# A change to a kernel

A Trainium2 kernel in Tile. Each change is traced through the code before it is run; then its result is given, and at the end why.

## The reference

~~~python
import math
import jax, jax.numpy as jnp
from jax import lax
import numpy as np
D_MODEL = 1024
BATCH = 1
SEQ = 512
DEPTH = 1
D_MIX = D_MODEL
D_SSM = D_MIX // 2
D_FNO = D_MIX - D_SSM
SSM_GROUP = 16
N_SSM_GROUPS = D_SSM // SSM_GROUP
SSM_STATE = 64
N_FOURIER_GROUPS = 4
FOURIER_GROUP = D_FNO // N_FOURIER_GROUPS
DT_MIN = 1e-3
DT_MAX = 1e-1
PEER_HEADS = 8
PEER_NKEYS = 128
PEER_EXPERTS = PEER_NKEYS * PEER_NKEYS
PEER_TOPK = 16
PEER_QDIM = 256
PEER_HALF = PEER_QDIM // 2
PEER_BLOCK = 128
RMS_EPS = 1e-6
kernel_name = "hybrid_s5_fnet_peer_encoder_block"
def rmsnorm(x, g):
    xf = x.astype(jnp.float32)
    y = xf * lax.rsqrt(jnp.mean(xf * xf, axis=-1, keepdims=True) + RMS_EPS)
    return (y * g.astype(jnp.float32)).astype(x.dtype)
def _ssm_combine(e_i, e_j):
    a_i, b_i = e_i
    a_j, b_j = e_j
    return a_j * a_i, a_j * b_i + b_j
def s5_scan(u, a_re, a_im, log_step, b_re, b_im, c_re, c_im, reverse):
    f32 = jnp.float32
    lam = lax.complex(a_re.astype(f32), a_im.astype(f32))
    step = jnp.exp(log_step.astype(f32))[:, None]
    lam_bar = jnp.exp(lam * step)
    b = lax.complex(b_re.astype(f32), b_im.astype(f32))
    b_bar = ((lam_bar - 1.0) / lam)[..., None] * b
    c = lax.complex(c_re.astype(f32), c_im.astype(f32))
    bu = jnp.einsum("gpc,bsgc->bsgp", b_bar, u.astype(jnp.complex64))
    a = jnp.broadcast_to(lam_bar, (1, u.shape[1]) + lam_bar.shape)
    _, states = lax.associative_scan(_ssm_combine, (a, bu), axis=1, reverse=reverse)
    return jnp.einsum("gcp,bsgp->bsgc", c, states).real
def token_mixer(h, w_in, ssm_a_re, ssm_a_im, ssm_log_step, ssm_b_re, ssm_b_im,
                ssm_c_re, ssm_c_im, ssm_d, w_glu, w_fourier, w_out):
    bsz, seq, _ = h.shape
    f32 = jnp.float32
    z = h @ w_in
    u = z[..., :D_SSM].astype(f32).reshape(bsz, seq, N_SSM_GROUPS, SSM_GROUP)
    y = (s5_scan(u, ssm_a_re[0], ssm_a_im[0], ssm_log_step[0], ssm_b_re[0], ssm_b_im[0],
                 ssm_c_re[0], ssm_c_im[0], reverse=False)
         + s5_scan(u, ssm_a_re[1], ssm_a_im[1], ssm_log_step[1], ssm_b_re[1], ssm_b_im[1],
                   ssm_c_re[1], ssm_c_im[1], reverse=True)
         + ssm_d.astype(f32) * u)
    y = jax.nn.gelu(y.reshape(bsz, seq, D_SSM), approximate=False)
    y_ssm = (y * jax.nn.sigmoid(y @ w_glu.astype(f32))).astype(h.dtype)
    f = z[..., D_SSM:].astype(f32).reshape(bsz, seq, N_FOURIER_GROUPS, FOURIER_GROUP)
    f = jnp.fft.fft2(f, axes=(1, 3), norm="ortho").real.astype(h.dtype)
    y_fno = jnp.einsum("bsgc,gcd->bsgd", f, w_fourier).reshape(bsz, seq, D_FNO)
    return jnp.concatenate([y_ssm, y_fno], axis=-1) @ w_out
def peer_ffn(h, w_query, sub_keys, expert_u, expert_v):
    bsz, seq, d = h.shape
    tokens = h.reshape(-1, PEER_BLOCK, d)
    def block(xb):
        t = xb.shape[0]
        q = (xb @ w_query).reshape(t, PEER_HEADS, 2, PEER_HALF)
        scores = jnp.einsum("thpd,hpkd->thpk", q, sub_keys).astype(jnp.float32)
        s_val, s_idx = lax.top_k(scores, PEER_TOPK)
        cand = s_val[:, :, 0, :, None] + s_val[:, :, 1, None, :]
        cand_idx = s_idx[:, :, 0, :, None] * PEER_NKEYS + s_idx[:, :, 1, None, :]
        n_cand = PEER_TOPK * PEER_TOPK
        top_val, top_pos = lax.top_k(cand.reshape(t, PEER_HEADS, n_cand), PEER_TOPK)
        expert_idx = jnp.take_along_axis(cand_idx.reshape(t, PEER_HEADS, n_cand), top_pos, axis=-1)
        gate = jax.nn.softmax(top_val, axis=-1)
        u_sel = expert_u[expert_idx]
        v_sel = expert_v[expert_idx]
        pre = jnp.einsum("thkd,td->thk", u_sel, xb).astype(jnp.float32)
        act = (jax.nn.gelu(pre, approximate=False) * gate).astype(xb.dtype)
        return jnp.einsum("thk,thkd->td", act, v_sel)
    return lax.map(block, tokens).reshape(bsz, seq, d)
def setup_inputs(seed: int = 0) -> dict:
    key = jax.random.key(seed)
    ks = jax.random.split(key, 20)
    nrm = jax.random.normal
    G, P, Cg = N_SSM_GROUPS, SSM_STATE, SSM_GROUP
    n_idx = jnp.arange(P, dtype=jnp.float32)
    x = nrm(ks[0], (BATCH, SEQ, D_MODEL), jnp.float32)
    norm1_g = 1.0 + 0.02 * nrm(ks[1], (DEPTH, D_MODEL), jnp.float32)
    w_in = nrm(ks[2], (DEPTH, D_MODEL, D_MIX), jnp.float32) * D_MODEL ** -0.5
    ssm_a_re = -0.5 + 0.01 * nrm(ks[3], (DEPTH, 2, G, P), jnp.float32)
    ssm_a_im = math.pi * n_idx + 0.01 * nrm(ks[4], (DEPTH, 2, G, P), jnp.float32)
    ssm_log_step = jax.random.uniform(ks[5], (DEPTH, 2, G), jnp.float32,
                                      math.log(DT_MIN), math.log(DT_MAX))
    b_scale = (2.0 * Cg) ** -0.5
    ssm_b_re = nrm(ks[6], (DEPTH, 2, G, P, Cg), jnp.float32) * b_scale
    ssm_b_im = nrm(ks[7], (DEPTH, 2, G, P, Cg), jnp.float32) * b_scale
    c_scale = P ** -0.5
    ssm_c_re = nrm(ks[8], (DEPTH, 2, G, Cg, P), jnp.float32) * c_scale
    ssm_c_im = nrm(ks[9], (DEPTH, 2, G, Cg, P), jnp.float32) * c_scale
    ssm_d = nrm(ks[10], (DEPTH, G, Cg), jnp.float32)
    w_glu = nrm(ks[11], (DEPTH, D_SSM, D_SSM), jnp.float32) * D_SSM ** -0.5
    w_fourier = nrm(ks[12], (DEPTH, N_FOURIER_GROUPS, FOURIER_GROUP, FOURIER_GROUP),
                    jnp.float32) * FOURIER_GROUP ** -0.5
    w_out = nrm(ks[13], (DEPTH, D_MIX, D_MODEL), jnp.float32) * D_MIX ** -0.5
    norm2_g = 1.0 + 0.02 * nrm(ks[14], (DEPTH, D_MODEL), jnp.float32)
    w_query = nrm(ks[15], (DEPTH, D_MODEL, PEER_HEADS * PEER_QDIM), jnp.float32) * D_MODEL ** -0.5
    sub_keys = nrm(ks[16], (DEPTH, PEER_HEADS, 2, PEER_NKEYS, PEER_HALF), jnp.float32) * PEER_HALF ** -0.5
    expert_u = nrm(ks[17], (DEPTH, PEER_EXPERTS, D_MODEL), jnp.float32) * D_MODEL ** -0.5
    expert_v = nrm(ks[18], (DEPTH, PEER_EXPERTS, D_MODEL), jnp.float32) * PEER_HEADS ** -0.5
    final_g = 1.0 + 0.02 * nrm(ks[19], (D_MODEL,), jnp.float32)
    return {"x": x, "norm1_g": norm1_g, "w_in": w_in, "ssm_a_re": ssm_a_re,
            "ssm_a_im": ssm_a_im, "ssm_log_step": ssm_log_step, "ssm_b_re": ssm_b_re,
            "ssm_b_im": ssm_b_im, "ssm_c_re": ssm_c_re, "ssm_c_im": ssm_c_im,
            "ssm_d": ssm_d, "w_glu": w_glu, "w_fourier": w_fourier, "w_out": w_out,
            "norm2_g": norm2_g, "w_query": w_query, "sub_keys": sub_keys,
            "expert_u": expert_u, "expert_v": expert_v, "final_g": final_g}
def reference(x, norm1_g, w_in, ssm_a_re, ssm_a_im, ssm_log_step, ssm_b_re, ssm_b_im,
              ssm_c_re, ssm_c_im, ssm_d, w_glu, w_fourier, w_out, norm2_g, w_query,
              sub_keys, expert_u, expert_v, final_g):
    for layer in range(DEPTH):
        h = rmsnorm(x, norm1_g[layer])
        x = x + token_mixer(h, w_in[layer], ssm_a_re[layer], ssm_a_im[layer],
                            ssm_log_step[layer], ssm_b_re[layer], ssm_b_im[layer],
                            ssm_c_re[layer], ssm_c_im[layer], ssm_d[layer], w_glu[layer],
                            w_fourier[layer], w_out[layer])
        h = rmsnorm(x, norm2_g[layer])
        x = x + peer_ffn(h, w_query[layer], sub_keys[layer], expert_u[layer], expert_v[layer])
    return rmsnorm(x, final_g)
_drawn_inputs = setup_inputs
def setup_inputs(seed=0):
    import zlib
    import numpy as np
    out = dict(_drawn_inputs(seed))
    spreads = {}
    factors = {'norm1_g': 2.806,
     'ssm_a_re': 64.0,
     'final_g': 8.041,
     'ssm_b_re': 2.685,
     'ssm_b_im': 2.727,
     'ssm_c_re': 2.715,
     'ssm_c_im': 2.677,
     'norm2_g': 4.136}
    for name, (base, spread) in spreads.items():
        noise = np.random.default_rng([zlib.crc32(name.encode()), seed]).standard_normal(out[name].shape)
        drawn = base * np.exp(spread * noise) if base else spread * noise
        out[name] = __import__('jax').numpy.asarray(drawn.astype(out[name].dtype))
    for name, factor in factors.items():
        out[name] = (out[name] * factor).astype(out[name].dtype)
    return out
~~~

## The kernel

This version passes the check below. Parts that the changes do not touch are left out, as marked.

~~~python
import math
from contextlib import ExitStack
import numpy as np
import concourse.bass as bass
import concourse.tile as tile
from concourse import mybir
from concourse.masks import make_identity
FT = mybir.dt.float32
FR = mybir.dt.float32r
I32 = mybir.dt.int32
U32 = mybir.dt.uint32
AF = mybir.ActivationFunctionType
OP = mybir.AluOpType
AX = mybir.AxisListType
S, D = 512, 1024
NT = S // 128
KD = D // 128
NGRP, PST, CG = 32, 64, 16
TC = 8
NCH = S // TC
HEADS, TOPK = 8, 16
# ... lines 22 to 24 left out
NDENSE = 3
# ... lines 26 to 29 left out
NROW, AHEAD = 8, 5
# ... lines 31 to 38 left out
def bc(ap, shape):
    return ap.to_broadcast(shape)
def build(ctx, tc, A, dbg=None, stop=None):
    nc = tc.nc
    ve, se, ge, te = nc.vector, nc.scalar, nc.gpsimd, nc.tensor
    consts = ctx.enter_context(tc.tile_pool(name="consts", bufs=1))
    keep = ctx.enter_context(tc.tile_pool(name="keep", bufs=1))
    blk = ctx.enter_context(tc.tile_pool(name="blk", bufs=2))
    psum = ctx.enter_context(tc.tile_pool(name="psum", bufs=2, space=bass.MemoryType.PSUM))
    dram = ctx.enter_context(tc.tile_pool(name="dram", bufs=1, space=bass.MemoryType.DRAM))
    def bank(tag, bufs):
        return psum.tile([128, 512], FT, tag=tag, bufs=bufs, name=tag)
    def acc_bank():
        return bank("acc", 4)
    def mm_bank():
        return bank("mm", 2)
# ... lines 55 to 57 left out
        te.matmul(ps, lhsT=ah, rhs=bh, start=first, stop=False)
        te.matmul(ps, lhsT=ah, rhs=bl, start=False, stop=False)
        te.matmul(ps, lhsT=al, rhs=bh, start=False, stop=last)
    pace = [None]
    def split(raw, shape, hi, lo, eng=None):
# ... lines 63 to 68 left out
    ident = consts.tile([128, 128], FT, name="ident")
    make_identity(nc, ident)
    eps = consts.tile([128, 1], FT, name="eps")
# ... lines 72 to 75 left out
    ov = A["out"].rearrange("(k j) d -> j k d", j=TC)
    def load_x(pool):
        x = [pool.tile([128, D], FT, name=f"x{i}") for i in range(NT)]
        for i in range(NT):
# ... lines 80 to 82 left out
    def rstd_of(ss):
        r = keep.tile([128, 1], FT, tag="rstd", bufs=4, name="rstd")
        se.activation(r, ss, AF.Sqrt, bias=eps, scale=1.0 / D)
        ve.reciprocal(r, r)
        return r
    def sumsq(xt):
        ss = keep.tile([128, 1], FT, tag="ss", bufs=4, name="ss")
        scr = blk.tile([128, D], mybir.dt.bfloat16, tag="scr", bufs=1, name="scr")
        se.activation(scr, xt, AF.Square, accum_out=ss)
        return ss
    def row(pool, name, tag=None, bufs=1):
        t = pool.tile([128, D], FT, name=name, tag=tag or name, bufs=bufs)
        nc.sync.dma_start(t, bass.AP(tensor=A[name].tensor, offset=A[name].offset, ap=[[0, 128], [1, D]]))
        return t
    def normed(xt, out, g):
        r = rstd_of(sumsq(xt))
        ve.scalar_tensor_tensor(out, xt, r, g, op0=OP.mult, op1=OP.mult)
    def turned_parts(t, hi, lo, i, bank=misc_bank):
        cs = slice(i * 128, (i + 1) * 128)
        pss = []
        for k in range(0, KD, 4):
            ps = bank()
            for a in range(4):
                te.transpose(ps[:, a * 128:(a + 1) * 128], t[:, (k + a) * 128:(k + a + 1) * 128], ident)
            pss.append(ps[:, :].rearrange("p (k t) -> p k t", k=4))
        for k, src in zip(range(0, KD, 4), pss):
            se.activation(hi[:, k:k + 4, cs], src, AF.Copy)
            ve.tensor_tensor(lo[:, k:k + 4, cs], src, hi[:, k:k + 4, cs].bitcast(FT), OP.subtract)
    left = ExitStack()
    ygp = left.enter_context(tc.tile_pool(name="ygp", bufs=1))
    fpl = left.enter_context(tc.tile_pool(name="fT", bufs=1))
    s5 = ExitStack()
    sc = s5.enter_context(tc.tile_pool(name="s5c", bufs=1, side="right"))
# ... lines 116 to 128 stand in the diff
    kd = dram.tile([8, CG, 4, (2 * TC - 1) * CG], FT, name="kd")
    def load(pool, name, shape, src=None, queue=None):
        t = pool.tile(shape, FT, name=name)
# ... lines 132 to 138 stand in the diff
    def w_parts(raw, eng=None):
        h, l = (blk.tile([128, 1024], FR, tag=t, bufs=2, name=t) for t in ("whi", "wlo"))
        split(raw, None, h, l, eng)
        return [t.rearrange("p (k c) -> p k c", k=KD) for t in (h, l)]
    def zT(ps, w, ts=slice(0, S)):
        h, l = w
        for k in range(KD):
            mm3(ps[:, ts], h[:, k], l[:, k], hTh[:, k, ts], hTl[:, k, ts], k == 0, k == KD - 1)
    def z_ssm(q, ps):
        se.activation(zc[q], ps, AF.Copy)
        nc.scalar.dma_start(zd[q].rearrange("j r k -> r j k"), zc[q].rearrange("r (j k) -> r j k", j=TC)[:, ::-1])
    def cmul(pool, ore, oim, ar, ai, br, bi, shape, conj_b=False, neg_im=False, eng=None):
        e = eng or ve
        t1, t2 = (pool.tile(shape, FT, tag=f"{'gm' if eng else 'cm'}{c}", name=f"cm{c}") for c in (1, 2))
        e.tensor_tensor(t1, ar, br, OP.mult)
        e.tensor_tensor(ore, ai, bi, OP.mult)
        e.tensor_tensor(ore, t1, ore, OP.add if conj_b else OP.subtract)
        e.tensor_tensor(t2, ai, br, OP.mult)
        e.tensor_tensor(oim, ar, bi, OP.mult)
        if neg_im:
            flat = (lambda t: t.rearrange("p g n c -> p (g n c)")) if len(shape) == 4 else (lambda t: t)
            ve.scalar_tensor_tensor(flat(oim), flat(t2), -1.0, flat(oim), op0=OP.mult, op1=OP.subtract)
        else:
# ... lines 162 to 172 stand in the diff
            nc.sync.dma_start(xt[h * 64:(h + 1) * 64], xv[2 * i + h])
        return xt
    xt = [load_tile(0)]
    g1 = row(sw, "norm1_g", tag="winT", bufs=2)
    xt.append(load_tile(1))
    raws = [w_raw(0)]
    xt.append(load_tile(2))
    raws.append(w_raw(1))
    xt.append(load_tile(3))
    G = NGRP
    step = sp.tile([128, G], FT, name="step")
    se.activation(step, lst, AF.Exp)
    dre = sp.tile([128, G], FT, name="dre")
    ve.tensor_tensor(dre, are, step, OP.mult)
    NA = 7
    ang = sp.tile([128, NA, G], FT, name="ang")
    ve.tensor_tensor(ang[:, 0], aim, step, OP.mult)
    for m in range(6):
        ve.tensor_scalar(ang[:, 1 + m], ang[:, 0], float(TC * 2 ** m), None, op0=OP.mult)
    rnd = sp.tile([128, NA, G], FT, name="rnd")
    ve.tensor_scalar(rnd, ang, 1.0 / (2 * math.pi), MAGIC, op0=OP.mult, op1=OP.add)
    ve.tensor_scalar(rnd, rnd, MAGIC, None, op0=OP.subtract)
    for c in (C1, C2, C3):
        ve.scalar_tensor_tensor(ang, rnd, -c, ang, op0=OP.mult, op1=OP.add)
    ve.tensor_scalar(ang, ang, PI_LO, -PI_LO, op0=OP.min, op1=OP.max)
    r1 = sp.tile([128, G], FT, name="r1")
    se.activation(r1, dre, AF.Exp)
    r8 = sc.tile([128, G], FT, name="r8")
    se.activation(r8, dre, AF.Exp, scale=float(TC))
    csn = sp.tile([128, 2, NA, G], FT, name="csn")
    cang = sp.tile([128, NA, G], FT, name="cang")
    ve.scalar_tensor_tensor(cang, ang, -1.0, ang, op0=OP.mult, op1=OP.max)
# ... lines 205 to 218 stand in the diff
    cim = load(sp, "ssm_c_im", [128, NGRP, CG])
# ... lines 220 to 273 stand in the diff
    for m in range(6):
        for c in range(2):
            ge.tensor_copy(rot[:, c, :, 2 ** m], csn[:, c, 1 + m])
    def turns(m, gs, eng):
        n = 2 ** m
# ... lines 279 to 302 stand in the diff
        shp = [128, GQ, TC + 1, CG]
        pvq = pv[:, :, :, gs].rearrange("p c n g -> p c g n")
        cmul(sw, v[:, 0], v[:, 1], bc(ck[:, 0, gs, None, :], shp), bc(ck[:, 1, gs, None, :], shp),
             bc(pvq[:, 0, :, :, None], shp), bc(pvq[:, 1, :, :, None], shp), shp, neg_im=True)
        bb = bbs[n % 2]
        for c, t in ((0, bre), (1, bim)):
            se.activation(bb[0:64, c, :, 0:16], t[0:64, gs], AF.Copy)
            se.activation(bb[64:128, c, :, 32:48], t[64:128, gs], AF.Copy)
        win = sw.tile([128, 2, GQ, TC, CG], FT, name="win")
        shp = [128, GQ, TC, CG]
        piq = pi[:, :, :, gs].rearrange("p c n g -> p c g n")
# ... lines 314 to 322 stand in the diff
            ps = mm_bank()
            for a in range(2):
                o = ps[:48, a * 256:a * 256 + (TC + 1) * CG]
                for c in range(2):
                    te.matmul(o, lhsT=bb[:, c, a2 + a], rhs=v[:, c, a2 + a].rearrange("p n c -> p (n c)"),
                              start=c == 0, stop=c == 1)
# ... lines 329 to 357 stand in the diff
        for g in range(GQ):
# ... lines 359 to 364 stand in the diff
        ve.memset(btv[:, :, :, 0:1], 0.0)
        cmul(sw, btv[:, 0, :, 1:], btv[:, 1, :, 1:], bv[:, 0], bv[:, 1], rot[:, 0, gs], rot[:, 1, gs], shp, conj_b=True)
        st = sw.tile([128, 2, GQ * W], FT, name="st")
        for c in range(2):
            ve.tensor_tensor_scan(st[:, c], rc.rearrange("p g w -> p (g w)"), bt[:, c], 0.0, OP.mult, OP.add)
        stv = st.rearrange("p c (g w) -> p c g w", w=W)[:, :, :, :NCH]
        sx = sw.tile([128, 2, GQ, NCH], FT, name="sx", bufs=2)
        rq = [rot[:, c, gs] for c in range(2)]
        ta, tb = (sw.tile(shp, FT, tag=f"cm{c}", name=f"cm{c}") for c in (1, 2))
        for c, oper in ((0, OP.subtract), (1, OP.add)):
            ve.tensor_tensor(ta, stv[:, c], rq[0], OP.mult)
# ... lines 376 to 384 stand in the diff
            te.matmul(o, lhsT=toep[:, g], rhs=u[:, g], start=True, stop=False)
            for c in range(2):
                te.matmul(o, lhsT=v[:, c, g, 1:].rearrange("p n c -> p (n c)"), rhs=sx[:, c, g], start=False, stop=c == 1)
# ... lines 388 to 406 stand in the diff
        ash = fp.tile([128, 4, 2, 128], FR, tag="ash", name="ash")
        asl = fp.tile([128, 4, 2, 128], FR, tag="asl", name="asl")
        for c in range(2):
            ps = acc_bank()
            te.matmul(ps, lhsT=dch[:, c * 128:(c + 1) * 128], rhs=wf.rearrange("q g d -> q (g d)"), start=True, stop=True)
            psv = ps[:, :].rearrange("p (g d) -> p g d", g=4)
            se.activation(ash[:, :, c], psv, AF.Copy)
            ve.tensor_tensor(asl[:, :, c], psv, ash[:, :, c].bitcast(FT), OP.subtract)
        fstate["a"] = ash, asl
# ... lines 416 to 422 stand in the diff
            split(raw, None, h, l, ge)
            tab.append((h, l))
    def columns(i):
        ash, asl = fstate["a"]
        pqh = fp.tile([128, 4, 2, 128], FR, tag="pqh", name="pqh")
        pql = fp.tile([128, 4, 2, 128], FR, tag="pql", name="pql")
        for a2 in range(2):
            ps = mm_bank()
            for a in range(2):
                g = 2 * a2 + a
                cs = slice(i * 128, (i + 1) * 128)
                mm3(ps[:, a * 256:(a + 1) * 256], fT[g][0][:, cs], fT[g][1][:, cs],
                    ash[:, g].rearrange("p c d -> p (c d)"), asl[:, g].rearrange("p c d -> p (c d)"), True, True)
            dh, dl = (t[:, 2 * a2:2 * a2 + 2].rearrange("p g c d -> p (g c d)") for t in (pqh, pql))
            se.activation(dh, ps, AF.Copy)
            ve.tensor_tensor(dl, ps, dh.bitcast(FT), OP.subtract)
        fstate["pq"] = pqh, pql
    def rows(i):
        tab, (pqh, pql) = fstate["tab"], fstate["pq"]
        if i == 0:
            fstate["acc"] = [acc_bank() for _ in range(4)]
        fac = fstate["acc"]
# ... lines 445 to 466 stand in the diff
        split(raw, None, h, l, ge)
        wg.append((h, l))
    def glu_input(k, eng=None):
        h = gp.tile([128, S], FR, name=f"ygh{k}")
        l = gp.tile([128, S], FR, name=f"ygl{k}")
# ... lines 472 to 493 stand in the diff
        h, l = ((pool or blk).tile([128, 1024], FR, tag=t, bufs=4 if pool else 2, name=t) for t in ("whi", "wlo"))
# ... lines 495 to 501 stand in the diff
    fac = fstate["acc"]
    ga = [mm_bank(), mm_bank()]
    def glu(cs, ks):
        for c in cs:
            for k in ks:
                o = slice(c * 128, (c + 1) * 128)
                mm3(ga[c], wg[k][0][:, o], wg[k][1][:, o], yp[k][0], yp[k][1], k == 0, k == 3)
    glu((0, 1), range(3))
    states_out(7)
    s5.close()
    hpool = ctx.enter_context(tc.tile_pool(name="hpool", bufs=1, side="right"))
    h2h = hpool.tile([128, KD, S], FR, name="h2h")
# ... lines 514 to 520 stand in the diff
        h = fpl.tile([128, S], FR, tag=f"fTh{g}", name="mfh")
        l = fpl.tile([128, S], FR, tag=f"fTl{g}", name="mfl")
        se.activation(h, fac[g], AF.Copy)
        ve.tensor_tensor(l, fac[g], h.bitcast(FT), OP.subtract)
        mix[4 + g] = (h, l)
    wr = {k: wo_raw(k) for k in (6, 7)}
    x = load_x(hpool)
    g2 = row(ms, "norm2_g")
    wo[6] = wo_parts(wr[6], ve, ms)
    wo[7] = wo_parts(wr[7], ge, ms)
    wr = {k: wo_raw(k) for k in (0, 1)}
    def wo_part(i, k, first, last):
        cs = slice(i * 128, (i + 1) * 128)
        for f in range(2):
            fs = slice(f * 512, (f + 1) * 512)
            mm3(po[i][f], mix[k][0][:, cs], mix[k][1][:, cs], wo[k][0][:, fs], wo[k][1][:, fs], first, last)
    po = {i: [acc_bank() for _ in range(2)] for i in range(2)}
    states_end(7, fp, "ash")
    glu_input(3)
    sg = [fp.tile([128, 2, S], FT, tag=t, name="sg") for t in ("ash", "asl")]
    se.activation(sg[0][:, 0, 0:1], eps, AF.Sigmoid)
# ... lines 542 to 545 left out
    mg = [tuple(fp.tile([128, S], FR, tag=f"tb{p}{c}", name="mg") for p in "hl") for c in range(2)]
    mg2 = [fp.tile([128, 2, S], FR, tag=f"pq{p}", name="mg") for p in "hl"]
    mg += [tuple(t[:, c] for t in mg2) for c in range(2)]
    for c in range(4):
        se.activation(sg[c // 2][:, c % 2], ga[c], AF.Sigmoid)
    wo[0] = wo_parts(wr[0], ge, ms)
    wo[1] = wo_parts(wr[1], ge, ms)
    wr = {k: wo_raw(k) for k in (2, 3)}
    for c in range(4):
        ve.tensor_tensor(sg[c // 2][:, c % 2], sg[c // 2][:, c % 2], yg[c], OP.mult)
        mix[c] = mg[c]
        split(sg[c // 2][:, c % 2], None, *mix[c])
    for i, new in ((2, mm_bank), (3, misc_bank)):
        po[i] = [new() for _ in range(2)]
# ... lines 560 to 562 left out
    wo[2] = wo_parts(wr[2], ge, ms)
# ... lines 564 to 568 left out
    xn = {}
    gpool = None
    seq = [("q", c) for c in range(16)] + [("u", b) for b in KEPT]
    PA = len(seq)
    for b in range(128):
        seq.append(("v", b))
        if b + 3 in FRESH:
            seq.append(("u", b + 3))
    N = len(seq)
    st = {}
    vpool = None
    acc = None
# ... lines 581 to 588 stand in the diff
        ts = slice(n * TD // 4, (n + 1) * TD // 4)
        nc.sync.dma_start(st["g", g][:, ts], gd[g, :, ts])
    def load(p):
        kind, b = seq[p]
        st["raw", p] = raw = block_tile(p, "raw", FT)
        if kind == "v":
            nc.sync.dma_start(raw, A["expert_v"][b * 128:(b + 1) * 128])
            if b not in FRESH:
                st["p", b] = pt = vpool.tile([128, TD], FT, tag="pre", bufs=5, name="pre")
                nc.sync.dma_start(pt, pre_d[KEPT.index(b)])
            if b == 0:
                for n in range(4):
                    load_gates(0, n)
            elif 2 <= b % IG <= 5 and b // IG + 1 < 128 // IG:
                load_gates(b // IG + 1, b % IG - 2)
            return
        src = A["w_query"][:, b * 128:(b + 1) * 128].rearrange("(k p) c -> p k c", p=128) if kind == "q" else A["expert_uT"][b]
        nc.sync.dma_start(raw.rearrange("p (k c) -> p k c", k=KD), src)
    def parts(p):
        h, l = block_tile(p, "whi", FR), block_tile(p, "wlo", FR)
        split(st.pop(("raw", p)), None, h, l, ve if seq[p][0] == "v" else ge)
        st["hl", p] = h, l
    def gated(p):
        b = seq[p][1]
        pt, gb = st.pop(("p", b)), st["g", b // IG]
        ve.tensor_tensor(pt, pt, gb[:, :, b % IG], OP.mult)
# ... lines 615 to 618 left out
    def product(p):
# ... lines 620 to 622 left out
        h, l = st.pop(("hl", p))
        if kind == "v":
            ah, al = st.pop(("a", b))
            for i in range(NDENSE):
                cs = slice(i * 128, (i + 1) * 128)
# ... lines 628 to 631 left out
        n = S if kind == "q" else TD
        h, l = (t.rearrange("p (k c) -> p k c", k=KD) for t in (h, l))
        st["ps", p] = ps = mm_bank()
        for k in range(KD):
            mm3(ps[:, :n], h[:, k], l[:, k], h2h[:, k, :n], h2l[:, k, :n], k == 0, k == KD - 1)
    def early(ps):
        yield
        for p in ps:
            st["ps", p] = mm_bank()
        for n in range(2):
            ts = slice(n * 256, (n + 1) * 256)
# ... lines 643 to 646 left out
            yield
    def after(p):
        kind, b = seq[p]
        if kind == "q":
            st["qT", b] = qT = topk.tile([128, S], FT, tag="qT", bufs=2, name="qT")
            se.activation(qT, st.pop(("ps", p)), AF.Copy)
        elif kind == "u":
            pt = (vpool or gpool).tile([128, TD], FT, tag="pre", bufs=5 if vpool else 2, name="pre")
            se.activation(pt, st.pop(("ps", p))[:, :TD], AF.Gelu)
# ... lines 656 to 659 left out
    def added(i):
        for f in range(2):
            fs = slice(f * 512, (f + 1) * 512)
            ve.tensor_tensor(x[i][:, fs], po[i][f], x[i][:, fs], OP.add)
    load(0)
    load(1)
    ahead = early((0, 1))
    for i in range(NT):
        for k in range(4):
            wo_part(i, k, False, k == 3)
# ... lines 670 to 676 stand in the diff
            parts(1)
    next(ahead)
    turned_parts(xn[NT - 2], h2h, h2l, NT - 2, acc_bank)
    next(ahead)
    turned_parts(xn[NT - 1], h2h, h2l, NT - 1, acc_bank)
    next(ahead)
    left.close()
    for i in range(NT):
# ... lines 685 to 687 left out
    gpool = ctx.enter_context(tc.tile_pool(name="gpool", bufs=2))
    tk = ExitStack()
    topk = tk.enter_context(tc.tile_pool(name="topk", bufs=1))
    iota = topk.tile([128, 128], FT, name="iota")
    nc.sync.dma_start(iota, bass.AP(tensor=A["iota"].tensor, offset=A["iota"].offset, ap=[[0, 128], [1, 128]]))
# ... lines 693 to 696 left out
    val = [topk.tile([128, 16, TOPK], FT, name=f"val{i}") for i in range(NT)]
    ix = [topk.tile([128, 16, TOPK], U32, name=f"ix{i}") for i in range(NT)]
    tiles = [*range(NDENSE, NT), *range(NDENSE)]
    def best(rows):
        for k in (slice(0, 8), slice(8, 16)):
            for out, pos, src in rows:
                ve.max(out[:, k], src)
            for out, pos, src in rows:
                ve.max_index(pos[:, k], out[:, k], src)
            if k.start == 0:
                for out, pos, src in rows:
                    ve.match_replace(src, out[:, k], src, NEG)
    sel, gat, turned = {}, {}, {}
    now, due = [0], []
    def later(steps, emit):
        due.append((now[0] + steps, emit))
    def choose(i):
# ... lines 714 to 720 left out
        for dst, src in ((cand, vv), (cide, iv)):
# ... lines 722 to 734 left out
        shp = [128, HEADS, TOPK]
# ... lines 736 to 750 left out
        gs_ = topk.tile([128, HEADS], FT, tag="gs", name="gs")
# ... lines 752 to 774 left out
        ps = misc_bank()
# ... lines 776 to 794 left out
        ps = acc_bank()
# ... lines 796 to 823 left out
    def gathered(i):
        ei, gt = gat[i]
        pr = keep.tile([128, 128], FT, name="pr")
        rows = {}
# ... lines 828 to 831 left out
        def fetch(n):
            if n < len(order):
                table, m = order[n]
                rows[n] = row = gpool.tile([128, D], FT, tag="row", bufs=NROW, name="row")
# ... lines 836 to 914 left out
    nc.sync.dma_start(gf, bass.AP(tensor=A["final_g"].tensor, offset=A["final_g"].offset, ap=[[0, 128], [1, D]]))
# ... lines 916 to 921 left out
        ve.scalar_tensor_tensor(x[i], x[i], r, gf, op0=OP.mult, op1=OP.mult)
# ... lines 923 to 961 left out
def kernel(**inputs):
# ... lines 963 to 966 left out
    A = {n: nc.dram_tensor(f"in_{n}_dram", v.shape, mybir.dt.from_np(v.dtype), kind="ExternalInput").ap()
         for n, v in arr.items()}
    A["out"] = nc.dram_tensor("out_0_dram", [S, D], FT, kind="ExternalOutput").ap()
# ... lines 970 to 973 left out
~~~

## The check

Each version is built for the chip and then run in the instruction-level simulator with its race detector on. The run must end, and the outputs must be finite and agree with the reference within bounds. A version can fail by a data race, a semaphore race, a deadlock, NaN or inf, wrong values, a read of memory that it has not written, or a refusal by the build. The simulator fills memory that was never written with NaN and refuses most reads of bytes that still belong to an earlier tile. Tile gives a tile its slot at its first write; tiles of one tag take their slots in the order in which the code first writes them, while other ready work may be reordered; a deadlock over slots is found when the kernel is built.

## Change 1, to the kernel above

~~~diff
--- before.py
+++ after.py
@@ -116,13 +116,13 @@
     sw = s5.enter_context(tc.tile_pool(name="s5w", bufs=1, side="right"))
     pro = ExitStack()
     sp = pro.enter_context(tc.tile_pool(name="pro", bufs=1))
-    start = ExitStack()
-    start.enter_context(tc.manual_schedule())
+    ctx.enter_context(tc.manual_schedule())
     hs_ = ExitStack()
     hp = hs_.enter_context(tc.tile_pool(name="hT", bufs=1, side="right"))
     hTh = hp.tile([128, KD, S], FR, name="hTh")
     hTl = hp.tile([128, KD, S], FR, name="hTl")
-    zc = [ygp.tile([128, S], FT, name=f"zc{q}") for q in range(4)]
+    zpair = [ygp.tile([128, 2, S], FT, tag=f"z{q}", name=f"zc{q}") for q in range(2)]
+    zc = [zpair[q // 2][:, q % 2] for q in range(4)]
     yg = zc
     zd = dram.tile([4, TC, 128, NCH], FT, name="zd")
     yd = dram.tile([4, 128, 8, NCH], FT, name="yd")
@@ -132,7 +132,7 @@
         (queue or nc.sync).dma_start(t, A[name] if src is None else src)
         return t
     def w_raw(c):
-        raw = blk.tile([128, 1024], FT, tag="raw", bufs=2, name="raw")
+        raw = blk.tile([128, 1024], FT, tag="raw", bufs=3, name="raw")
         nc.sync.dma_start(raw.rearrange("p (k c) -> p k c", k=KD),
                           A["w_in"][:, c * 128:(c + 1) * 128].rearrange("(k p) c -> p k c", p=128))
         return raw
@@ -162,11 +162,13 @@
             e.tensor_tensor(oim, t2, oim, OP.subtract if conj_b else OP.add)
     lst = sp.tile([128, NGRP], FT, name="lst")
     ls = A["ssm_log_step"]
+    warm = consts.tile([128, 1], FT, name="warm")
+    se.activation(warm, eps, AF.Exp)
     for d in range(2):
-        nc.gpsimd.dma_start(lst[d * 64:(d + 1) * 64],
+        nc.scalar.dma_start(lst[d * 64:(d + 1) * 64],
                             bass.AP(tensor=ls.tensor, offset=ls.offset + d * NGRP, ap=[[0, 64], [1, NGRP]]))
-    aim = load(sp, "ssm_a_im", [128, NGRP], queue=nc.gpsimd)
-    are = load(sp, "ssm_a_re", [128, NGRP], queue=nc.gpsimd)
+    aim = load(sp, "ssm_a_im", [128, NGRP], queue=nc.scalar)
+    are = load(sp, "ssm_a_re", [128, NGRP], queue=nc.scalar)
     def load_tile(i):
         xt = sw.tile([128, D], FT, tag="v", bufs=3, name="xt") if i < 3 else sw.tile([128, D], FT, tag="win", name="xt")
         for h in range(2):
@@ -205,14 +207,6 @@
     ve.tensor_scalar(cang, cang, -1.0, math.pi / 2, op0=OP.mult, op1=OP.add)
     se.activation(csn[:, 1], ang, AF.Sin)
     se.activation(csn[:, 0], cang, AF.Sin)
-    zp = [acc_bank() for _ in range(4)]
-    w = []
-    for i in range(NT):
-        normed(xt[i], xt[i], g1)
-        if i < 2:
-            w.append(w_parts(raws[i], ge))
-        if i:
-            turned_parts(xt[i - 1], hTh, hTl, i - 1)
     bre = load(sc, "ssm_b_re", [128, NGRP, CG])
     bim = load(sc, "ssm_b_im", [128, NGRP, CG])
     cre = load(sp, "ssm_c_re", [128, NGRP, CG])
@@ -220,54 +214,6 @@
     raws += [w_raw(2), w_raw(3)]
     wf = load(sc, "w_fourier", [128, 4, 128], A["w_fourier"].rearrange("g q d -> q g d"))
     dch = load(sc, "dft_c", [128, 256])
-    for q in range(2):
-        zT(zp[q], w[q], slice(0, 256))
-    turned_parts(xt[3], hTh, hTl, 3)
-    for q in range(4):
-        if q < 2:
-            zT(zp[q], w[q], slice(256, 512))
-            w.append(w_parts(raws[q + 2]))
-        else:
-            zT(zp[q], w[q])
-        z_ssm(q, zp[q])
-    start.close()
-    pw = sp.tile([128, 2, TC + 1, G], FT, name="pw")
-    ve.memset(pw[:, 0, 0], 1.0)
-    ve.memset(pw[:, 1, 0], 0.0)
-    ve.tensor_tensor(pw[:, 0, 1], r1, csn[:, 0, 0], OP.mult)
-    ve.tensor_tensor(pw[:, 1, 1], r1, csn[:, 1, 0], OP.mult)
-    n = 1
-    while n < TC:
-        shp = [128, n, G]
-        cmul(sw, pw[:, 0, n + 1:2 * n + 1], pw[:, 1, n + 1:2 * n + 1], pw[:, 0, 1:n + 1], pw[:, 1, 1:n + 1],
-             bc(pw[:, 0, n:n + 1], shp), bc(pw[:, 1, n:n + 1], shp), shp)
-        n *= 2
-    kap = sp.tile([128, 2, G], FT, name="kap")
-    num = sp.tile([128, G], FT, name="num")
-    ve.tensor_scalar(num, pw[:, 0, 1], -1.0, None, op0=OP.add)
-    cmul(sw, kap[:, 0], kap[:, 1], num, pw[:, 1, 1], are, aim, [128, G], conj_b=True)
-    den = sp.tile([128, G], FT, name="den")
-    den2 = sp.tile([128, G], FT, name="den2")
-    ve.tensor_tensor(den, are, are, OP.mult)
-    ve.tensor_tensor(den2, aim, aim, OP.mult)
-    ve.tensor_tensor(den, den, den2, OP.add)
-    ve.reciprocal(den, den)
-    ve.tensor_tensor(kap, kap, bc(den[:, None, :], [128, 2, G]), OP.mult)
-    ck = sc.tile([128, 2, G, CG], FT, name="ck")
-    shp = [128, G, CG]
-    cmul(sw, ck[:, 0], ck[:, 1], cre, cim, bc(kap[:, 0, :, None], shp), bc(kap[:, 1, :, None], shp), shp)
-    pv = sc.tile([128, 2, TC + 1, G], FT, name="pv")
-    pe_ = sp.tile([128, 2, TC + 1, G], FT, name="pe_")
-    pi = sc.tile([128, 2, TC, G], FT, name="pi")
-    ve.tensor_copy(pv[0:64], pw[0:64])
-    for c in range(2):
-        ve.tensor_copy(pv[64:128, c], pw[64:128, c, ::-1])
-    shp = [128, TC + 1, G]
-    cmul(sw, pe_[:, 0], pe_[:, 1], pw[:, 0], pw[:, 1],
-         bc(csn[:, 0, 1:2], shp), bc(csn[:, 1, 1:2], shp), shp, conj_b=True)
-    for c in range(2):
-        ve.tensor_copy(pi[0:64, c], pe_[0:64, c, 0:TC])
-        ve.tensor_copy(pi[64:128, c], pe_[64:128, c, TC:0:-1])
     rot = sc.tile([128, 2, G, NCH], FT, name="rot")
     ve.memset(rot[:, 0, :, 0:1], 1.0)
     ve.memset(rot[:, 1, :, 0:1], 0.0)
@@ -279,24 +225,82 @@
         shp = [128, gs.stop - gs.start, n - 1]
         cmul(sw, rot[:, 0, gs, n + 1:2 * n], rot[:, 1, gs, n + 1:2 * n], rot[:, 0, gs, 1:n], rot[:, 1, gs, 1:n],
              bc(rot[:, 0, gs, n:n + 1], shp), bc(rot[:, 1, gs, n:n + 1], shp), shp, eng=eng)
-    for m in range(1, 5):
-        turns(m, slice(0, G), ge)
+    ck = sc.tile([128, 2, G, CG], FT, name="ck")
+    pv = sc.tile([128, 2, TC + 1, G], FT, name="pv")
+    pi = sc.tile([128, 2, TC, G], FT, name="pi")
+    def powers():
+        pw = sp.tile([128, 2, TC + 1, G], FT, name="pw")
+        ve.memset(pw[:, 0, 0], 1.0)
+        ve.memset(pw[:, 1, 0], 0.0)
+        ve.tensor_tensor(pw[:, 0, 1], r1, csn[:, 0, 0], OP.mult)
+        ve.tensor_tensor(pw[:, 1, 1], r1, csn[:, 1, 0], OP.mult)
+        n = 1
+        while n < TC:
+            shp = [128, n, G]
+            cmul(sw, pw[:, 0, n + 1:2 * n + 1], pw[:, 1, n + 1:2 * n + 1], pw[:, 0, 1:n + 1], pw[:, 1, 1:n + 1],
+                 bc(pw[:, 0, n:n + 1], shp), bc(pw[:, 1, n:n + 1], shp), shp)
+            n *= 2
+            yield
+        yield
+        kap = sp.tile([128, 2, G], FT, name="kap")
+        num = sp.tile([128, G], FT, name="num")
+        ve.tensor_scalar(num, pw[:, 0, 1], -1.0, None, op0=OP.add)
+        cmul(sw, kap[:, 0], kap[:, 1], num, pw[:, 1, 1], are, aim, [128, G], conj_b=True)
+        den = sp.tile([128, G], FT, name="den")
+        den2 = sp.tile([128, G], FT, name="den2")
+        ve.tensor_tensor(den, are, are, OP.mult)
+        ve.tensor_tensor(den2, aim, aim, OP.mult)
+        ve.tensor_tensor(den, den, den2, OP.add)
+        ve.reciprocal(den, den)
+        ve.tensor_tensor(kap, kap, bc(den[:, None, :], [128, 2, G]), OP.mult)
+        yield
+        shp = [128, G, CG]
+        cmul(sw, ck[:, 0], ck[:, 1], cre, cim, bc(kap[:, 0, :, None], shp), bc(kap[:, 1, :, None], shp), shp)
+        yield
+        pe_ = sp.tile([128, 2, TC + 1, G], FT, name="pe_")
+        ve.tensor_copy(pv[0:64], pw[0:64])
+        for c in range(2):
+            ve.tensor_copy(pv[64:128, c], pw[64:128, c, ::-1])
+        yield
+        shp = [128, TC + 1, G]
+        cmul(sw, pe_[:, 0], pe_[:, 1], pw[:, 0], pw[:, 1],
+             bc(csn[:, 0, 1:2], shp), bc(csn[:, 1, 1:2], shp), shp, conj_b=True)
+        for c in range(2):
+            ve.tensor_copy(pi[0:64, c], pe_[0:64, c, 0:TC])
+            ve.tensor_copy(pi[64:128, c], pe_[64:128, c, TC:0:-1])
+    powers = powers()
+    GQ = 4
+    W = NCH + 1
+    bbs = [sw.tile([128, 2, GQ, 48], FT, name=f"bb{n}") for n in range(2)]
+    for t in bbs:
+        ge.memset(t, 0.0)
+    zp = [acc_bank() for _ in range(4)]
+    w = []
+    for i in range(NT):
+        normed(xt[i], xt[i], g1)
+        if i < 2:
+            w.append(w_parts(raws[i], ge))
+            turns(2 * i + 1, slice(0, G), ge)
+            turns(2 * i + 2, slice(0, G), ge)
+        if i:
+            turned_parts(xt[i - 1], hTh, hTl, i - 1)
+        next(powers)
+    for q in range(2):
+        zT(zp[q], w[q], slice(0, 256))
+    turned_parts(xt[3], hTh, hTl, 3)
+    for _ in powers:
+        pass
     pro.close()
     fT = []
-    def z_fourier(g):
+    def z_fourier(g, w):
         ps = acc_bank()
-        zT(ps, w_parts(w_raw(4 + g)))
+        zT(ps, w)
         h = fpl.tile([128, S], FR, tag=f"fTh{g}", name="fTh")
         l = fpl.tile([128, S], FR, tag=f"fTl{g}", name="fTl")
         se.activation(h, ps, AF.Copy)
         ve.tensor_tensor(l, ps, h.bitcast(FT), OP.subtract)
         fT.append((h, l))
-    GQ = 4
-    W = NCH + 1
-    bbs = [sw.tile([128, 2, GQ, 48], FT, name=f"bb{n}") for n in range(2)]
-    for t in bbs:
-        ge.memset(t, 0.0)
-    s5w, s5u = {}, {}
+    s5w, s5u, s5x = {}, {}, {}
     def weights(n):
         gs = slice(n * GQ, (n + 1) * GQ)
         v = sw.tile([128, 2, GQ, TC + 1, CG], FT, name="v", bufs=3)
@@ -314,9 +318,17 @@
         cmul(sw, win[:, 0], win[:, 1], bc(bre[:, gs, None, :], shp), bc(bim[:, gs, None, :], shp),
              bc(piq[:, 0, :, :, None], shp), bc(piq[:, 1, :, :, None], shp), shp, eng=ge)
         turns(5, gs, ge)
-        rc = sw.tile([128, GQ, W], FT, name="rc", bufs=2)
-        ge.tensor_copy(rc, bc(r8[:, gs, None], [128, GQ, W]))
-        ge.memset(rc[:, :, 0:1], 0.0)
+        s5w[n] = v, win
+    def kernels(n):
+        gs = slice(n * GQ, (n + 1) * GQ)
+        v, win = s5w[n]
+        bb = bbs[n % 2]
+        winT = sw.tile([128, 2, GQ, 128], FT, name="winT", bufs=2)
+        for c in range(2):
+            ps = mm_bank()
+            for a in range(GQ):
+                te.transpose(ps[:, a * 128:(a + 1) * 128], win[:, c, a].rearrange("p n c -> p (n c)"), ident)
+            se.activation(winT[:, c].rearrange("p g n -> p (g n)"), ps, AF.Copy)
         kf = sw.tile([48, GQ, (TC + 1) * CG], FT, name="kf")
         kb0 = sw.tile([16, GQ, CG], FT, name="kb0")
         for a2 in range(0, GQ, 2):
@@ -329,29 +341,27 @@
             pv2 = ps[:, :].rearrange("p (a n) -> p a n", a=2)
             se.activation(kf[:, a2:a2 + 2], pv2[:48, :, 0:(TC + 1) * CG], AF.Copy)
             se.activation(kb0[:, a2:a2 + 2], pv2[32:48, :, TC * CG:(TC + 1) * CG], AF.Copy)
+        rc = sw.tile([128, GQ, W], FT, name="rc", bufs=2)
+        se.activation(rc, bc(r8[:, gs, None], [128, GQ, W]), AF.Copy)
+        ge.memset(rc[:, :, 0:1], 0.0)
         ve.tensor_tensor(kf[0:16, :, 0:CG], kf[0:16, :, 0:CG], kb0, OP.add)
-        nc.scalar.dma_start(kd[n, :, :, (TC - 1) * CG:], kf[0:16, :, 0:TC * CG])
-        nc.scalar.dma_start(kd[n, :, :, 0:(TC - 1) * CG], kf[32:48, :, CG:TC * CG])
-        winT = sw.tile([128, 2, GQ, 128], FT, name="winT", bufs=2)
-        for c in range(2):
-            ps = mm_bank()
-            for a in range(GQ):
-                te.transpose(ps[:, a * 128:(a + 1) * 128], win[:, c, a].rearrange("p n c -> p (n c)"), ident)
-            se.activation(winT[:, c].rearrange("p g n -> p (g n)"), ps, AF.Copy)
+        nc.sync.dma_start(kd[n, :, :, 0:(TC - 1) * CG], kf[32:48, :, CG:TC * CG])
+        nc.sync.dma_start(kd[n, :, :, (TC - 1) * CG:], kf[0:16, :, 0:TC * CG])
+        s5w[n] = v, rc, winT
+    def toeplitz(n):
         toep = sw.tile([128, GQ, TC * CG], FT, name="toep", bufs=2)
         for g in range(GQ):
             src = kd[n, :, g]
-            nc.scalar.dma_start(toep[:, g], bass.AP(tensor=src.tensor, offset=src.offset,
-                                                    ap=[[CG, TC], [GQ * (2 * TC - 1) * CG, CG], [1, TC * CG]]))
-        s5w[n] = v, rc, winT, toep
-    s5x = {}
+            nc.sync.dma_start(toep[:, g], bass.AP(tensor=src.tensor, offset=src.offset,
+                                                  ap=[[CG, TC], [GQ * (2 * TC - 1) * CG, CG], [1, TC * CG]]))
+        s5w[n] += (toep,)
+    def inputs(q):
+        us = s5u[q] = sw.tile([128, 8, NCH], FT, name="us", bufs=2)
+        nc.sync.dma_start(us, zd[q].rearrange("j (c g) k -> (j c) g k", g=8))
     def states_in(n):
         gs = slice(n * GQ, (n + 1) * GQ)
         q, go = n // 2, n % 2 * GQ
-        v, rc, winT, toep = s5w.pop(n)
-        if not go:
-            us = s5u[q] = sw.tile([128, 8, NCH], FT, name="us", bufs=2)
-            nc.scalar.dma_start(us, zd[q].rearrange("j (c g) k -> (j c) g k", g=8))
+        winT = s5w[n][2]
         u = s5u[q][:, go:go + GQ]
         b = misc_bank()
         bv = b[:, :].rearrange("p (c g k) -> p c g k", c=2, g=GQ)
@@ -359,6 +369,11 @@
             for c in range(2):
                 te.matmul(bv[0:64, c, g], lhsT=winT[:, c, g, 0:64], rhs=u[:, g], start=True, stop=True)
                 te.matmul(bv[64:128, c, g], lhsT=winT[:, c, g, 64:128], rhs=u[:, g, ::-1], start=True, stop=True)
+        s5x[n] = bv, u
+    def scan(n):
+        gs = slice(n * GQ, (n + 1) * GQ)
+        bv, u = s5x[n]
+        rc = s5w[n][1]
         shp = [128, GQ, NCH]
         bt = sw.tile([128, 2, GQ * W], FT, name="bt", bufs=2)
         btv = bt.rearrange("p c (g w) -> p c g w", w=W)
@@ -376,9 +391,11 @@
             ve.tensor_tensor(tb, stv[:, 1 - c], rq[1], OP.mult)
             ve.tensor_tensor(sx[0:64, c], ta[0:64], tb[0:64], oper)
             ve.tensor_tensor(sx[64:128, c, :, ::-1], ta[64:128], tb[64:128], oper)
-        s5x[n] = q, go, v, toep, u, sx
+        s5x[n] = u, sx
     def states_out(n):
-        q, go, v, toep, u, sx = s5x.pop(n)
+        q, go = n // 2, n % 2 * GQ
+        u, sx = s5x.pop(n)
+        v, rc, winT, toep = s5w.pop(n)
         py = misc_bank()
         for g in range(GQ):
             o = py[:, g * NCH:(g + 1) * NCH]
@@ -388,19 +405,14 @@
         ys = sw.tile([128, GQ, NCH], FT, name="ys", bufs=2)
         se.activation(ys.rearrange("p g k -> p (g k)"), py[:, :GQ * NCH], AF.Copy)
         nc.scalar.dma_start(yd[q, :, go:go + GQ], ys)
-        s5x[n] = q, go
     def states_end(n, pool=sw, tag="yT"):
-        q, go = s5x.pop(n)
+        q, go = n // 2, n % 2 * GQ
         if go:
             yT = pool.tile([128, S], FT, tag=tag, name="yT")
-            nc.scalar.dma_start(yT.rearrange("r (i k) -> r i k", i=TC), yd[q].rearrange("(i c) g k -> (c g) i k", i=TC))
+            nc.sync.dma_start(yT.rearrange("r (i k) -> r i k", i=TC), yd[q].rearrange("(i c) g k -> (c g) i k", i=TC))
             ve.scalar_tensor_tensor(yT, zc[q], ssd[:, q:q + 1], yT, op0=OP.mult, op1=OP.add)
             se.activation(yg[q], yT, AF.Gelu)
             dump(f"yg{q}", yg[q])
-    def states(n):
-        states_in(n)
-        states_out(n)
-        states_end(n)
     fp = left.enter_context(tc.tile_pool(name="fo", bufs=1))
     fstate = {}
     def fourier_weights():
@@ -416,7 +428,7 @@
     def tables(i):
         tab = fstate["tab"] = []
         for c in range(2):
-            raw = blk.tile([128, 512], FT, tag="raw", bufs=2, name="raw")
+            raw = blk.tile([128, 512], FT, tag="raw", bufs=3, name="raw")
             nc.sync.dma_start(raw, A["dft_t"][c, i * 128:(i + 1) * 128])
             h = fp.tile([128, 512], FR, tag=f"tbh{c}", name="tbh")
             l = fp.tile([128, 512], FR, tag=f"tbl{c}", name="tbl")
@@ -445,22 +457,42 @@
         for g in range(4):
             for c in range(2):
                 mm3(fac[g], pqh[:, g, c], pql[:, g, c], tab[c][0], tab[c][1], i == 0 and c == 0, i == NT - 1 and c == 1)
-    def fourier(i):
-        tables(i)
-        columns(i)
-        rows(i)
     weights(0)
+    for q in range(4):
+        if q < 2:
+            zT(zp[q], w[q], slice(256, 512))
+            w.append(w_parts(raws[q + 2], ge))
+        else:
+            zT(zp[q], w[q])
+        z_ssm(q, zp[q])
+    raws = [w_raw(4), w_raw(5)]
+    inputs(0)
+    kernels(0)
     weights(1)
-    states(0)
-    for g in range(4):
-        z_fourier(g)
-        weights(2 + g)
-        states(1 + g)
+    w = w_parts(raws[0], ge)
+    toeplitz(0)
+    states_in(0)
+    for n in range(4):
+        scan(n)
+        kernels(n + 1)
+        if n < 2:
+            raws.append(w_raw(6 + n))
+        z_fourier(n, w)
+        if n < 3:
+            w = w_parts(raws[n + 1], ge)
+        if n % 2:
+            inputs(n // 2 + 1)
+        toeplitz(n + 1)
+        states_out(n)
+        states_in(n + 1)
+        weights(n + 2)
+        if n:
+            states_end(n - 1)
     hs_.close()
     gp = left.enter_context(tc.tile_pool(name="glu", bufs=1))
     wg, yp, mix = [], [], {}
     def glu_weights(k):
-        raw = blk.tile([128, 512], FT, tag="raw", bufs=2, name="raw")
+        raw = blk.tile([128, 512], FT, tag="raw", bufs=3, name="raw")
         nc.sync.dma_start(raw, A["w_glu"][k * 128:(k + 1) * 128])
         h = gp.tile([128, 512], FR, name=f"wgh{k}")
         l = gp.tile([128, 512], FR, name=f"wgl{k}")
@@ -472,22 +504,30 @@
         split(yg[k], None, h, l, eng)
         yp.append((h, l))
     fourier_weights()
-    weights(6)
-    states(5)
-    for k in range(4):
-        glu_weights(k)
-    fourier(0)
-    weights(7)
-    glu_input(0, ge)
-    glu_input(1, ge)
-    states(6)
-    fourier(1)
-    glu_input(2, ge)
-    fourier(2)
-    tables(3)
-    ctx.enter_context(tc.manual_schedule())
+    tables(0)
+    for n in range(4, 7):
+        scan(n)
+        kernels(n + 1)
+        columns(n - 4)
+        if n == 5:
+            inputs(3)
+        toeplitz(n + 1)
+        rows(n - 4)
+        states_out(n)
+        states_in(n + 1)
+        if n + 2 < 8:
+            weights(n + 2)
+        tables(n - 3)
+        states_end(n - 1)
+        if n < 6:
+            glu_weights(2 * n - 8)
+            glu_weights(2 * n - 7)
+        else:
+            glu_input(0, ge)
+            glu_input(1, ge)
+            glu_input(2, ge)
     def wo_raw(k):
-        raw = blk.tile([128, 1024], FT, tag="raw", bufs=2, name="raw")
+        raw = blk.tile([128, 1024], FT, tag="raw", bufs=3, name="raw")
         nc.sync.dma_start(raw, A["w_out"][k * 128:(k + 1) * 128])
         return raw
     def wo_parts(raw, eng, pool=None):
@@ -495,7 +535,7 @@
         split(raw, None, h, l, eng)
         return h, l
     columns(3)
-    states_in(7)
+    scan(7)
     wr = {k: wo_raw(k) for k in (4, 5)}
     wo = {k: wo_parts(wr[k], ge) for k in (4, 5)}
     rows(3)
@@ -514,7 +554,6 @@
     h2l = hpool.tile([128, KD, S], FR, name="h2l")
     hnat = hpool.tile([128, D], FT, name="hnat")
     ms = left.enter_context(tc.tile_pool(name="ms", bufs=1))
-    wp = left.enter_context(tc.tile_pool(name="xn", bufs=2))
     ga += [misc_bank(), misc_bank()]
     glu((2, 3), range(3))
     for g in range(4):
@@ -581,8 +620,8 @@
     credit = [0.0]
     first = 0
     def block_tile(p, tag, dt):
-        own = p % 3 == 2
-        return (gpool if own else blk).tile([128, 1024], dt, tag=tag, bufs=1 if own else 2, name=tag)
+        own = p % 3 == 2 and tag != "raw"
+        return (gpool if own else blk).tile([128, 1024], dt, tag=tag, bufs=3 if tag == "raw" else 1 if own else 2, name=tag)
     def load_gates(g, n):
         if n == 0:
             st["g", g] = vpool.tile([128, TD, IG], FT, tag="gb", bufs=2, name="gb")
@@ -670,7 +709,7 @@
             if i > 1 and k == 1:
                 turned_parts(xn[i - 2], h2h, h2l, i - 2, acc_bank)
         added(i)
-        xn[i] = hnat if i >= NDENSE else wp.tile([128, D], FT, tag="xn", name="xn")
+        xn[i] = hnat if i >= NDENSE else ygp.tile([128, D], FT, tag=f"z{i % 2}", name="xn")
         normed(x[i], xn[i], g2)
         if i == 1:
             parts(0)
~~~

### Trace

1. Inventory, in diff order.
- `manual_schedule` moves from a closed stack `start` to `ctx`, so the whole body runs under it. `zc` becomes halves of two `[128, 2, S]` tiles, tags `z0`/`z1`.
- `raw` goes to bufs=3 at every printed site.
- `warm` is new, and three small loads move to the scalar queue.
- The rmsnorm/turn loop moves below the `rot` set-up. The coefficient code becomes the generator `powers`.
- `weights` is split into `weights`, `kernels` and `toeplitz`. `states_in` is split into `inputs`, `states_in` and `scan`.
- The main loops become two software pipelines.
- `wp` is removed, so `xn` lives in `ygp` tags `z0`/`z1`. `block_tile` keeps all `raw` tiles in `blk`.

2. Generator. The `while` loop runs at n=1, 2, 4 and yields three times; the bare `yield` is the fourth. The loop over `NT` makes four `next(powers)` calls, and `for _ in powers: pass` then emits `kap`, `ck`, `pv`, `pe_` and `pi`. `pro.close()` follows, and `weights(0)`, the first reader of `ck`, `pv` and `pi`, comes after it. `cre`, `cim` and `csn` have no later printed reader. Complete.

3. Rotations. At i=0 the calls are `turns(1)`, `turns(2)`; at i=1 they are `turns(3)`, `turns(4)`. That is the old 1..4 in order, all on `ge`, with `turns(5, gs, ge)` still in `weights`. Every power exists before its reader.

4. Slots of `raw`. Tiles 0, 1 and 2 fill the three slots. `raws += [w_raw(2), w_raw(3)]` now stands above the loop with `w_parts(raws[i], ge)`. So the fourth tile needs raw 0's slot, and raw 0's last read is written later in the code. Does this close a cycle? The blocked DMA is on sync, and behind it there are `wf` and `dch`. Inside the manual schedule, the `ge` work in front of the split of raw 0 is the `rot` copies from `csn` and the memsets of `bbs`. `csn` comes from the scalar-queue loads, and `rot[..., 0:1]` from VectorE. The split itself needs raw 0, already loaded, and the first `whi`/`wlo` slots. VectorE's `normed` needs `xt` and `g1`, both queued on sync before `w_raw(3)`. None of these needs `w_raw(3)`, `wf` or `dch`. With order held per engine, sync stalls and is released. Only if the manual schedule demanded one total order over all engines would the build find a deadlock. The printed lines do not settle that.

5. Later `raw` tiles: raws 2 and 3 are split at q=0 and q=1 before `w_raw(4)`, `w_raw(5)`. In the loop, `w_raw(6)`, `w_raw(7)` follow the split of `raws[0]`. `whi`/`wlo` have two slots, and `w_parts(raws[2], ge)` comes after both `zT` calls on `w[0]`. No other forward release appears here.

6. S5 slots, first pipeline. `v` (3): at trip n, `states_out(n)` precedes `weights(n + 2)`, leaving n+1 and n+2 live. `win` (1): `kernels(n + 1)` transposes it before `weights(n + 2)` rewrites it; `win` of tile 0 follows `turned_parts(xt[3], ...)`. `bbs`: index 0 is rewritten for n=2 after `kernels(0)`. `rc` (2): n+1 is made after `scan(n)`. `winT` (2): n+1 arrives after `states_in(n)`. `toep` (2): n+1 is made while n is live, and n-1 went with `states_out(n-1)`. All fit.

7. Inputs and states. `inputs(0)` precedes the loops; trips 1, 3 and 5 call `inputs(1)`, `inputs(2)`, `inputs(3)`, each before `states_in(2)`, `(4)`, `(6)`. `us` has two slots: us[2] at trip 3 reuses us[0], last read by `states_out(1)` in trip 1. `s5w[n]` grows 2, 3, 4 entries, matching index 2 in `states_in`, index 1 in `scan` and the four-way pop. `states_end` runs for 1..5 and later 7; 0 and 6 do nothing, since `go` is 0. `yg[0]`, `yg[1]`, `yg[2]` are written at trips 2, 4 and 6, before the three `glu_input` calls.

8. PSUM. The tags take 4+2+2 = 8 banks. `misc` alternates: bank for `bv` of n, `py` of n, `bv` of n+1, and `scan(n)` reads `bv` before the reuse. `z_fourier` takes `acc` after `z_ssm` empties it. `fac` holds all four `acc` banks from `rows(0)`; `kernels` and `columns` use `mm`. The Trainium skill's PSUM page states that a `first_mm` matmul clears bits over its whole bank and quadrants. The halves of `zp` are finished groups in sequence, and no other group enters a `fac` bank.

9. Tables: `tables(0)` is first; trips 4, 5 and 6 use `rows(0..2)` and then load 1, 2, 3. `columns(3)` and `rows(3)` follow with table 3. All eight `weights`, `kernels` and `toeplitz` calls occur.

10. `xn` in `ygp`: `[128, D]` is 4096 B, as is `[128, 2, S]`. xn[0] takes `z0` after the `sg * yg` products, the last printed `yg` reads. xn[2] takes `z0` again after `turned_parts(xn[0], ...)` at i=2, k=1. xn[2] is turned before `left.close()`, and xn[3] is `hnat`.

11. Space while hT, S5 and `fo` pools are open, per partition: `s5c` about 32160; `s5w` 65184 with `rc` padded; hT 32768; `ygp` 8192; fT 16384; `blk` 12288+8192+8192+2048 = 30720; `fo` 24576. The sum is 209984. Printed `keep` and `consts` add about 1.4 KB, giving about 211.4 KB against about 208 KiB. `glu` (32768) replaces hT exactly. Hidden constants could eat the remainder but are not printed. In the late phase, `blk` gains 4096 and `gpool` loses 4096.

12. Operands: `se.activation(rc, bc(r8...), AF.Copy)` is a ScalarE SBUF read with step 0, legal. `warm` reads `eps`, whose write falls in left-out lines. The two `kd` DMAs write disjoint column ranges, and `toeplitz` reads the same DRAM tile afterwards.

13. Weighing: no ordering, naming or value fault appears. The riskiest new access is the fourth `raw` write, closed by `w.append(w_parts(raws[i], ge))`, which runs on another engine with no need of the blocked queue. The tight space sum is second. The forecast is a pass, with a build-time deadlock as the main alternative.

Verdict before the run: it passes the check (chance of passing: 66 in 100).

### Result

The version passed the check.

## Why change 1 passed

A near version produced NaN or inf:

~~~text
NonfiniteError: zd_102 has 65536 nan elements, 100%
~~~

From that version to this one:

~~~diff
--- before.py
+++ after.py
@@ -459,5 +459,4 @@
                 mm3(fac[g], pqh[:, g, c], pql[:, g, c], tab[c][0], tab[c][1], i == 0 and c == 0, i == NT - 1 and c == 1)
     weights(0)
-    inputs(0)
     for q in range(4):
         if q < 2:
@@ -468,4 +467,5 @@
         z_ssm(q, zp[q])
     raws = [w_raw(4), w_raw(5)]
+    inputs(0)
     kernels(0)
     weights(1)
~~~

The easiest place to break is the moved read of `zd`. `z_ssm(q, zp[q])` writes `zd[q]` by `nc.scalar.dma_start`; `inputs(q)` reads it by `nc.sync.dma_start(us, zd[q]...)`. Tile takes a read-after-write dependency from accesses already traced, so the writer must come earlier in the code. Here `inputs(0)` follows the `for q in range(4)` loop, where all four `z_ssm` calls stand, and therefore waits for the write of `zd[0]`. Before the change the load stood inside `states_in`, also after that loop.

The near version puts `inputs(0)` straight after `weights(0)`, ahead of that loop. No write of `zd` has been traced there, so nothing makes the load wait. The simulator fills unwritten memory with NaN. Its message, `zd_102 has 65536 nan elements, 100%`, matches the size of one `zd[q]`: 8 x 128 x 64 = 65536 (the whole tile holds 262144). The message does not name the reading instruction, but the load in `inputs` is the only printed read of `zd`, and the call `inputs(0)` is the only line that differs between the two versions. The deciding rule comes from the code's order and the Tile notes, with the message confirming it. The near version on a chip is not run.

The trace in hindsight. The forecast was right. Step 7 came nearest: it put each `inputs` call before its `states_in`, but never asked whether `z_ssm` had written `zd` first. That order decides the case, and step 13 named the fourth `raw` write as riskiest instead.

Step 7 is false in "`states_end` runs for 1..5": the printed `states_end(n - 1)` calls give 0..5. The space sum recounts to 209952, with `s5c` at 32128.

The pass settles step 4's open deadlock and step 11's hidden constants for the build. Step 8's third PSUM tag and step 12's `eps` write rested on left-out lines. The printed `keep` and `consts` tiles of step 11 recount to 1344 bytes with 32-byte padding (`ident`, `eps`, `warm`, `rstd`, `ss` and `pr`), so "about 1.4 KB" is slightly high.

To carry over. When a software pipeline pulls a DRAM load out of its consumer into a function of its own, find the write of those same bytes and check that its call stands earlier in the code than the load, besides checking that the load precedes its reader.
